# A change to a kernel

A Trainium2 kernel in Tile. Each change is traced through the code before it is run; then its result is given, and at the end why.

## The inputs

From the reference program:

~~~python
D_MODEL = 1024
BATCH = 1
SEQ = 256
DEPTH = 2
GRID_W = 64
CTX_LEN = 256
NORM_EPS = 1e-6
ML_WIDTH = D_MODEL
ML_HEADS = 4
ML_HD = ML_WIDTH // ML_HEADS
ML_CHUNK = 64
ML_M_INIT = -1e30
LRU_WIDTH = D_MODEL
LRU_BLOCKS = 16
LRU_BD = LRU_WIDTH // LRU_BLOCKS
LRU_CONV = 4
LRU_C = 8.0
RW_WIDTH = D_MODEL
RW_HD = 64
RW_HEADS = RW_WIDTH // RW_HD
RW_DECAY_RANK = 64
RW_ICLR_RANK = 64
RW_GATE_RANK = 128
RW_DECAY_SCALE = math.exp(-0.5)
RW_LN_EPS = 64e-5
FFN_HIDDEN = -(-8 * D_MODEL // (3 * 256)) * 256
N_BRANCHES = 3
RW_SPLITS = (RW_WIDTH, RW_WIDTH, RW_WIDTH, 2 * RW_DECAY_RANK, 2 * RW_ICLR_RANK, RW_GATE_RANK)
RW_SEG = 3 * RW_WIDTH + 2 * RW_DECAY_RANK + 2 * RW_ICLR_RANK + RW_GATE_RANK
IN_NAMES = ('ml_q', 'ml_k', 'ml_v', 'ml_o', 'ml_i', 'ml_f', 'lru_x', 'lru_gate', 'rw', 'merge')
IN_SPLITS = (ML_WIDTH, ML_WIDTH, ML_WIDTH, ML_WIDTH, 2 * ML_HEADS, 2 * ML_HEADS, LRU_WIDTH, LRU_WIDTH, RW_SEG, N_BRANCHES * D_MODEL)
IN_WIDTH = sum(IN_SPLITS)
~~~

The reference program's inputs, by name, type and shape:

~~~text
x: float32 [1, 256, 1024]
c: float32 [1, 1024]
ctx: float32 [1, 256, 1024]
c_ctx: float32 [1024]
w_mod: float32 [2, 1024, 6144]
b_mod: float32 [2, 6144]
norm1_w: float32 [2, 1024]
norm2_w: float32 [2, 1024]
w_in: float32 [2, 1024, 12688]
ml_ig_b: float32 [2, 2, 4]
ml_fg_b: float32 [2, 2, 4]
ml_norm_w: float32 [2, 1024]
lru_conv_w: float32 [2, 4, 1024]
lru_conv_b: float32 [2, 1024]
lru_gr_w: float32 [2, 2, 16, 64, 64]
lru_gr_b: float32 [2, 2, 1024]
lru_gi_w: float32 [2, 2, 16, 64, 64]
lru_gi_b: float32 [2, 2, 1024]
lru_lambda: float32 [2, 2, 1024]
rw_mu: float32 [2, 3456]
rw_decay0: float32 [2, 2, 1024]
rw_decay_up: float32 [2, 2, 64, 1024]
rw_iclr0: float32 [2, 2, 1024]
rw_iclr_up: float32 [2, 2, 64, 1024]
rw_gate_up: float32 [2, 128, 1024]
rw_k_k: float32 [2, 1024]
rw_k_a: float32 [2, 1024]
rw_r_k: float32 [2, 1024]
rw_ln_w: float32 [2, 1024]
rw_ln_b: float32 [2, 1024]
out_ml: float32 [2, 1024, 1024]
out_lru: float32 [2, 1024, 1024]
out_rw: float32 [2, 1024, 1024]
w_out: float32 [2, 1024, 1024]
w_ffn_in: float32 [2, 1024, 5632]
w_ffn_out: float32 [2, 2816, 1024]
final_norm_w: float32 [1024]
~~~

## The kernel

This version passes the check below. Parts that the changes do not touch are left out, as marked.

~~~python
import math
from contextlib import ExitStack
import numpy as np
import concourse.bacc as bacc
import concourse.bass as bass
import concourse.tile as tile
from concourse import mybir
from concourse.bass_utils import run_bass_kernel_spmd
F32 = mybir.dt.float32
F32R = mybir.dt.float32r
AF = mybir.ActivationFunctionType
ALU = mybir.AluOpType
AX = mybir.AxisListType
PSUM = bass.MemoryType.PSUM
# ... lines 15 to 18 left out
S = 256
T = 512
# ... lines 21 to 39 left out
DMR = 5000
# ... lines 41 to 52 left out
LAT = 60
# ... lines 54 to 81 left out
BLK = {n: i for i, n in enumerate(B_IN)}
# ... lines 83 to 118 left out
def layout(inp):
# ... lines 120 to 134 left out
    for l in range(L):
# ... lines 136 to 146 left out
        for j, s in enumerate(("ml_ig_b", "ml_fg_b")):
# ... lines 148 to 164 left out
        for p in range(8):
            for j, n in enumerate("rkv"):
                wb(f"{n}{p}", w[:, rwo + 1024 * j + 128 * p:rwo + 1024 * j + 128 * p + 128])
            wb(f"lx{p}", w[:, lxo + 128 * p:lxo + 128 * p + 128])
            wb(f"lg{p}", w[:, lxo + 1024 + 128 * p:lxo + 1024 + 128 * p + 128])
            for j, n in enumerate(("mq", "mk", "mv", "mo")):
                wb(f"{n}{p}", w[:, 1024 * j + 128 * p:1024 * j + 128 * p + 128])
            for b, n in enumerate(("out_ml", "out_lru", "out_rw")):
                wb(f"mg{b}_{p}", w[:, mgo + 1024 * b + 128 * p:mgo + 1024 * b + 128 * p + 128])
                wb(f"out{b}_{p}", f[n][l][:, 128 * p:128 * p + 128])
            wb(f"wo{p}", f["w_out"][l][:, 128 * p:128 * p + 128])
            for j, n in enumerate(("rw_decay_up", "rw_iclr_up")):
                for d in range(2):
                    m = f[n][l, d][:, 128 * p:128 * p + 128]
                    aux[l, p, :, 256 * j + 128 * d:256 * j + 128 * d + 128] = np.concatenate([m, m], 0)
            wB[l, p] = _blk(f["w_ffn_out"][l][:, 128 * p:128 * p + 128])
        for j in range(HC):
            wb(f"fg{j}", f["w_ffn_in"][l][:, 128 * j:128 * j + 128])
            wb(f"fu{j}", f["w_ffn_in"][l][:, HID + 128 * j:HID + 128 * j + 128])
        for j, s in enumerate(("lru_gr_w", "lru_gi_w")):
            a = f[s][l]
            lruw[l, :, :, :, j, :] = a.reshape(2, 8, 128, 64).transpose(2, 1, 0, 3)
    o["vecs"], o["wA"], o["wB"], o["wM"], o["aux"], o["gup"], o["lruw"] = vecs, wA, wB, f["w_mod"], aux, gup, lruw
    o["fnw"] = _cols(f["final_norm_w"])
    c = constants()
    o["cst"] = np.concatenate([c[n] for n, _ in CST], 1)
    return o
class KB:
    def __init__(self, tc, es, A):
        self.tc, self.nc, self.A, self.es = tc, tc.nc, A, es
        self.sd = "left"
        self.cst = self.pool("cst", 1)
        self.pw = self.pool("pw", 2)
        self.ps = self.pool("ps", 2, space=PSUM)
        self.dr = self.pool("dr", 2, space=DRAM)
        nc = self.nc
        c = self.cst.tile([128, NCST], F32, name="cst")
        nc.scalar.dma_start(out=c, in_=A["cst"])
        self.c = {n: c[:, o:o + k] for n, (o, k) in COFF.items()}
        self.ident = self.c["ident"]
        self.cost, self.cols, self.done = 0.0, 0.0, set()
        self.wx, self.nraw = None, 0
        self.now, self.free, self.locks = 0.0, {"V": 0.0, "S": 0.0}, set()
        self.one = self.cst.tile([128, 1], F32, name="one")
        nc.vector.memset(self.one, 1.0)
        self.mhalf = self.cst.tile([128, 1], F32, name="mhalf")
        nc.vector.memset(self.mhalf, -0.5)
    def pool(self, name, bufs, es=None, **kw):
        return (es or self.es).enter_context(self.tc.tile_pool(name=name, bufs=bufs, **{**({} if "space" in kw else {"reuse_waits": "tile"}), **kw}))
    def psum(self, tag, shape, bufs=None):
        return self.ps.tile(shape, F32, name=tag, tag=tag, bufs=bufs)
    def mm(self, n=T):
# ... lines 217 to 224 stand in the diff
        else:
            self.nc.tensor.matmul(out, x, ident, start=True, stop=True)
    def mmul(self, out, lhsT, rhs, start=True, stop=True, quads=False):
        self.nc.tensor.matmul(out, lhsT, rhs, start=start, stop=stop)
        m, n = 1, 1
        for v in lhsT.shape[1:]:
            m *= v
        for v in rhs.shape[1:]:
            n *= v
        if rhs.dtype == F32R:
            c = 0.45 * n + 2 if n >= 256 else 232
        elif m <= 32:
            c = 12 + 0.4 * n
        elif quads:
            c = 10 + 0.5 * n
        elif m <= 64:
            c = 26 + 0.9 * n
        else:
            c = 1.72 * n if n > 2 else 205
        self.cost += c
        self.cols += n * lhsT.shape[0] / 128
    def took(self, sw=SW):
        r = ("pe", self.cost + sw, self.cols)
        self.cost = self.cols = 0.0
        return r
    def op(self, e, cost, after=0.0):
        self.free[e] = max(self.free[e], self.since - (LAT if e == self.by else 0), after) + cost
        return self.free[e]
    def at(self, e, cost):
        t = self.op(e, cost)
        return ("on", t - SL, t + LAT, e)
    def end(self, e, cost):
        return ("at", self.op(e, cost) + LAT)
    def weave(self, tasks, cols):
        live = [[g, 0.0, None, False, 0.0, None] for g in tasks]
        fill = live[-1]
        self.now, recent = 0.0, []
        self.free = {"V": 0.0, "S": 0.0, "G": 0.0}
        tick, count, burst = TICK, 0.0, False
        def can(c):
            return c is None or (c[1] not in self.locks if c[0] == "lock" else c in self.done)
        eng = mybir.EngineType
        with self.tc.manual_schedule(engines={eng.PE, eng.SP, eng.DVE, eng.Activation, eng.Pool}):
            i = None
            while live:
                if i is None:
                    ok = [x for x in live if can(x[2])]
                    ready = [x for x in ok if x[1] <= self.now]
# ... lines 273 to 284 left out
                    elif fill in ready:
                        if sum(c for _, c in recent) < cols + (HYS if burst else -HYS):
                            i = fill
                        burst = i is fill
# ... lines 289 to 302 left out
                if k == "pe":
# ... lines 304 to 307 left out
                    if i is fill:
# ... lines 309 to 316 left out
                if k == "wait":
# ... lines 318 to 328 left out
    def split(self, hi, lo, x):
        n = x.shape[-1]
        for a in range(0, n, 512) if len(x.shape) == 2 else (None,):
            i = slice(None) if a is None else (slice(None), slice(a, min(a + 512, n)))
            self.nc.scalar.copy(hi[i], x[i])
            self.nc.vector.tensor_tensor(out=lo[i], in0=x[i], in1=hi[i].bitcast(F32), op=ALU.subtract)
    def rawtile(self):
        self.nraw += 1
        if self.wx is not None and self.nraw % (self.wxn + 2) >= 2:
            return self.wx.tile([128, 1024], F32, name="wx", tag="wx", bufs=self.wxn)
        return self.pw.tile([128, 1024], F32, name="wraw", tag="wraw", bufs=2)
    def more(self, es, n):
        self.wx, self.wxn = self.pool("wx", n, es, side=self.sd), n
# ... lines 342 to 347 left out
    def wpart(self, raw, i, n=512, pool=None):
        if pool is None:
# ... lines 350 to 360 left out
    def gemm(self, ps, w, a, t0=0, n=T, start=True, stop=True, koff=0, nk=KC):
# ... lines 362 to 368 left out
    def gemm2(self, pss, blocks, a, t0=0, hooks=None, pool=None, mid=None, raws=None):
        raws = raws or [self.wraw(self.A["wA"][b]) for b in blocks]
        ws = {}
        def run(ns, ks, t0, t1, first, last, hooks):
            for k in ks:
                for n in ns:
# ... lines 375 to 377 left out
                    for i, (x, y) in enumerate(((0, 1), (0, 0), (1, 0))):
                        self.nc.tensor.matmul(pss[n][:, t0:t1], w[x][:, k % 4], a[y][:, k, t0:t1], start=first and k == ks[0] and i == 0, stop=last and k == ks[-1] and i == 2)
                if k in hooks:
                    hooks[k]()
        if mid is not None:
# ... lines 383 to 386 left out
        if hooks is None:
# ... lines 388 to 391 left out
        for n in range(2):
            if pool is None:
                del ws[n, 0]
            run((n,), range(4), S, T, False, True, {})
    def products(self, jobs, h):
# ... lines 397 to 399 left out
        def part(n, i, first=False):
            hi, lo = (self.pw.tile([128, 512], F32R, name=x, tag=x, bufs=3) for x in ("whi", "wlo"))
            x = raw[n][:, 512 * i:512 * i + 512]
            self.nc.scalar.copy(hi, x)
# ... lines 404 to 417 left out
        for n, (_, t0, take) in enumerate(jobs):
# ... lines 419 to 421 left out
            for k in range(KC):
                if k % 4 == 0:
                    yield ("until", ("w", w_id, 2 * n + k // 4))
                for i, (x, y) in enumerate(((0, 1), (0, 0), (1, 0))):
                    self.mmul(ps[:, t0:], w[2 * n + k // 4][x][:, k % 4], h[y][:, k, t0:], start=k == 0 and i == 0, stop=k == KC - 1 and i == 2)
# ... lines 427 to 429 left out
                    if k == 4 and n + 2 < len(jobs):
                        raw.append(self.wraw(self.A["wA"][jobs[n + 2][0]], eng=self.nc.scalar))
                if k == 3:
                    while self.stores:
                        self.stores.pop(0)()
            yield ("aside", evac(n, ps), self.now + PED)
        yield ("until", ("evac", w_id, len(jobs) - 1))
        while self.stores:
            self.stores.pop(0)()
    def params(self, l):
        nc = self.nc
        v = self.cst.tile([128, NVEC], F32, name="vecs", tag="vecs", bufs=1)
        nc.scalar.dma_start(out=v, in_=self.A["vecs"][l])
        self.v = v
        d = self.cst.tile([128, 27 * 2 + 16 * 2 + 8 * 3 + 64], F32, name="dvec", tag="dvec", bufs=1)
        self.omm, self.hmu = d[:, 0:27], d[:, 27:54]
        nc.vector.tensor_scalar(self.omm, self.vec("mu"), -1.0, 1.0, ALU.mult, ALU.add)
        nc.vector.tensor_scalar(self.hmu, self.vec("mu"), 0.5, None, ALU.mult)
        self.hdec, self.hicl = d[:, 54:70], d[:, 70:86]
        nc.vector.tensor_scalar(self.hdec, self.vec("decay0"), 0.5, None, ALU.mult)
        nc.vector.tensor_scalar(self.hicl, self.vec("iclr0"), 0.5, None, ALU.mult)
        self.hka, self.omka, self.hnw = d[:, 86:94], d[:, 94:102], d[:, 102:110]
        nc.vector.tensor_scalar(self.hka, self.vec("k_a"), 0.5, None, ALU.mult)
        nc.vector.tensor_scalar(self.omka, self.vec("k_a"), -0.5, 1.0, ALU.mult, ALU.add)
        nc.vector.tensor_scalar(self.hnw, self.vec("ml_norm"), 0.5, None, ALU.mult)
        self.spn, self.spp = d[:, 110:126], d[:, 126:142]
        self.hgr, self.hgi = d[:, 142:158], d[:, 158:174]
        nc.vector.tensor_scalar(self.hgr, self.vec("gr_b"), 0.5, None, ALU.mult)
        nc.vector.tensor_scalar(self.hgi, self.vec("gi_b"), 0.5, None, ALU.mult)
    def vec(self, name, j=None):
        o, n = VOFF[name]
        if j is None:
            return self.v[:, o:o + n]
        return self.v[:, o + j:o + j + 1]
    def rw_pools(self, es):
        self.re = self.pool("re", 1, es, side=self.sd)
        self.rl = self.pool("rl", 1, es, side=self.sd)
    def shifted(self, ps, j, ns, out):
        nc = self.nc
        p3 = ps.rearrange("p (s t) -> p s t", s=ns)
        o3 = out.rearrange("p (s t) -> p s t", s=ns)
        nc.scalar.activation(out=o3, in_=p3, func=AF.Identity, scale=self.omm[:, j:j + 1])
        yield self.at("S", 686)
        for a, b in ((slice(1, S), slice(0, S - 1)), (slice(0, S - 1), slice(1, S))):
            nc.vector.scalar_tensor_tensor(out=o3[:, :, a], in0=p3[:, :, b], scalar=self.hmu[:, j:j + 1], in1=o3[:, :, a], op0=ALU.mult, op1=ALU.add)
            yield self.at("V", 748)
    def tmp(self, shape, tag="tmp", bufs=1):
        return self.re.tile(shape, F32, name=tag, tag=tag, bufs=bufs)
# ... lines 478 to 485 stand in the diff
        nc = self.nc
        V, SC = nc.vector, nc.scalar
        re, rl = self.re, self.rl
        self.low = {}
        for i, n in enumerate(("dd", "ad")):
            x, xd = (re.tile([128, T], F32, name=t, tag=t, bufs=2 if t == "th" else 1) for t in (("kap", "th"), ("bp", "ah"))[i])
            yield from self.shifted(pss[i], 24 + i, 2, x)
            if n == "dd":
                SC.activation(out=x, in_=x, func=AF.Tanh)
                yield self.at("S", 632)
            for d in range(2):
                nc.sync.dma_start(out=xd[64 - 64 * d:128 - 64 * d], in_=x[64 * d:64 * d + 64])
            yield ("wait", DMS)
            self.low[n] = []
            for d, (a, b) in enumerate(((x, xd), (xd, x))):
                hi = re.tile([128, T], F32R, name="lowhi", tag="al")
                st = rl.tile([128, T], F32R, name=f"{n}{d}")
                SC.copy(st[0:64], a[0:64])
                yield self.at("S", 619)
                SC.copy(hi[64:128], b[64:128])
                yield self.at("S", 617)
                V.tensor_tensor(out=st[64:128], in0=b[64:128], in1=hi[64:128].bitcast(F32), op=ALU.subtract)
                yield self.at("V", 689)
                self.low[n].append(st)
        self.done.add(("low", l))
    def rw_gd(self, l, t0):
        def take(ps):
            x = self.stage()
            yield from self.shifted(ps[:, t0:], 26, (T - t0) // S, x[:, t0:])
            self.nc.scalar.activation(out=x[:, t0:], in_=x[:, t0:], func=AF.Tanh, scale=0.5)
            yield self.at("S", 632)
            self.nc.vector.tensor_scalar(x[:, t0:], x[:, t0:], 0.5, 0.5, ALU.mult, ALU.add)
            yield self.at("V", 421)
            self.gd = self.rl.tile([128, 2, T], F32R, name="gd", tag="UV0", bufs=2)
            self.split(self.gd[:, 0, t0:], self.gd[:, 1, t0:], x[:, t0:])
            yield ("at", self.op("V", 693, self.op("S", 620) + LAT) + LAT)
            self.done.add(("gd", l))
            return None
        return ((l, BLK["gd"]), t0, take)
    def rw_gate(self, l, t0):
        nc = self.nc
        self.gate = self.dr.tile([128, KC, T], F32, name="gate")
        yield ("until", ("gd", l))
        raw = self.rl.tile([128, 1024], F32, name="gup", tag="bkT", bufs=2)
        nc.sync.dma_start(out=raw, in_=self.A["gup"][l])
        yield ("wait", 4500)
        w = [self.rl.tile([128, KC, 128], F32R, name="gw", tag=x, bufs=2) for x in ("UV0", "UV1")]
        for i in range(2):
            hi, lo = (x[:, 4 * i:4 * i + 4].rearrange("p k c -> p (k c)") for x in w)
            x = raw[:, 512 * i:512 * i + 512]
            nc.scalar.copy(hi, x)
# ... lines 537 to 540 left out
        for p in range(KC):
            gp = self.psum(("sc", "xy")[p % 2], [128, T], 1)
            for i, (v, g) in enumerate(((0, 1), (0, 0), (1, 0))):
                self.mmul(gp[:, t0:], w[v][:, p], self.gd[:, g, t0:], start=i == 0, stop=i == 2)
            yield self.took(SWL)
            if store:
                store()
                yield ("wait", GWT)
            y = self.rl.tile([128, T], F32, name="gy", tag="Y", bufs=2)
            nc.scalar.copy(y[:, t0:], gp[:, t0:])
# ... lines 551 to 554 left out
    def rw_proj(self, l, q, ctx_out):
# ... lines 556 to 566 left out
        for j in range(2):
            for i, n in enumerate("kvr"):
                yield job(j, i, n, (8, 16, 0)[i] + 2 * q + j, S if n == "r" and not ctx_out else 0)
    def rw_prep(self, l, u, ctx_out):
        nc = self.nc
        V, G, SC = nc.vector, nc.gpsimd, nc.scalar
# ... lines 573 to 584 left out
        PL = rl.tile([128, 2, 2, 8, 1], F32, name="PL", bufs=3)
# ... lines 586 to 588 left out
        def axsplit(x):
            ah, al = (re.tile([128, 512], F32R, name=n) for n in ("ah", "al"))
            SC.copy(ah, x)
# ... lines 592 to 595 left out
        def low(w, x, m):
            ps = self.sm([128, 2, S])
            for d in range(2):
                c = slice(256 * m + 128 * d, 256 * m + 128 * d + 128)
                self.mmul(ps[:, d], w[0][:, c], x[d][:, ts], True, False)
                self.mmul(ps[:, d], w[1][:, c], x[d][:, ts], False, True)
# ... lines 602 to 611 left out
            at = re.tile([128, 2, S], F32, name="at", bufs=2)
# ... lines 613 to 639 left out
        def rows(j, x):
# ... lines 641 to 663 left out
            yield ("at", self.free["V"] + LAT)
            return bk
        def chunks(bks, sc1):
            if u > 1:
                yield ("until", ("chain", l, u - 2))
            Am = rl.tile([128, 2, 2, 8, 64], F32, name="Am", bufs=2)
            for d in range(2):
                yield ("lock", "sm")
                pss = [self.sm([128, 8, 64]) for _ in range(2)]
                for c in range(8):
                    for j in range(2):
                        for hd in range(2):
                            R, o = slice(64 * hd, 64 * hd + 64), 64 * (hd ^ j)
                            self.mmul(pss[j][o:o + 64, c, 0:n], bks[j][R, d, c], kr[R, j, d, c, 0:n], quads=True)
                    yield self.took(0.0)
                mk = self.c["masks"][:, 64 * d:64 * d + n]
                for j in range(2):
                    V.tensor_tensor(out=Am[:, j, d, :, 0:n], in0=pss[j][:, :, 0:n], in1=mk[:, None, :].broadcast_to([128, 8, n]), op=ALU.mult)
                    self.op("V", 155 + 8.3 * n)
                self.locks.discard("sm")
                yield ("at", self.free["V"] + LAT)
            for j in range(2):
                for x in range(2):
                    for k in range(2 if BLOCKED[l] else 0):
                        b = 64 * x + 32 - 32 * j + 16 * k
                        nc.sync.dma_start(out=sc1[k, x, j].rearrange("q s t -> s q t"), in_=Am[b:b + 16, j, :, :, 16 * k:16 * k + 16].rearrange("p d c t -> p (d c) t"))
                    if not BLOCKED[l]:
                        b = 64 * x + 32 - 32 * j
                        nc.sync.dma_start(out=sc1[x, j].rearrange("q s t -> s q t"), in_=Am[b:b + 32, j, :, :, 0:32].rearrange("p d c t -> p (d c) t"))
            yield ("spawn", (self.rw_solve32, self.rw_solve16)[BLOCKED[l]](l, u, Am, sc1))
            yield ("spawn", self.rw_tok(l, u, ctx_out, bks, bp, v, dict(kr=kr, Am=Am, PL=PL)))
# ... lines 695 to 702 left out
        for b in range(4):
            self.mmul(ss[:, b], sq[:, b // 2, 128 * (b % 2):128 * (b % 2) + 128], self.c["bones"])
# ... lines 705 to 709 left out
        t = self.op("G", PW, t + LAT)
# ... lines 711 to 754 left out
    def rw_tok(self, l, u, ctx_out, bks, bp, v, unit):
        nc = self.nc
        V, G, SC = nc.vector, nc.gpsimd, nc.scalar
        rl = self.rl
        yo = bool(u % 2 or ctx_out)
        PL = unit["PL"]
        HJ = [(hd, j) for hd in range(2) for j in range(2)]
        R = [slice(64 * hd, 64 * hd + 64) for hd in range(2)]
        for j in range(2):
            G.tensor_tensor(out=bks[j], in0=bks[j], in1=PL[:, j].broadcast_to([128, 2, 8, 64]), op=ALU.mult)
            t = self.op("G", 1904, self.free["V"])
        vr = self.tmp([128, 8, 2, 32], "kt", 2)
        SC.copy(vr[:, ::-1, :, ::-1].rearrange("p c j t -> p j c t"), v.rearrange("p j (c t) -> p j c t", t=CH))
# ... lines 768 to 772 left out
        UV = [rl.tile([128, 2, 8, 64], F32, name=f"UV{j}", bufs=2) for j in range(2)]
        for d in range(2):
            yield ("lock", "sm")
            ps = self.sm([128, 8, 64])
            for c in range(8):
                for hd, j in HJ:
                    b = 64 * (hd ^ j) + 32 * j
                    x = vr[R[hd], c, j] if d else v[R[hd], j, CH * c:CH * c + CH]
                    self.mmul(ps[b:b + 32, c], x, self.ident[R[hd], R[hd]])
            yield self.took()
            for j in range(2):
                SC.copy(UV[j][:, d], ps)
# ... lines 785 to 789 left out
        if yo:
# ... lines 791 to 795 left out
            for hd in range(2):
                self.mmul(bps[R[hd]], self.c["bones"][:, hd:hd + 1].broadcast_to([128, 64]), bp)
# ... lines 798 to 802 left out
        yield ("at", t + LAT)
        bkT = rl.tile([128, 2, 2, 8, 64], F32, name="bkT", bufs=2)
        for d in range(2):
            yield ("lock", "sm")
            pss = [self.sm([128, 8, 64]) for _ in range(2)]
            for c in range(8):
                for j in range(2):
                    for hd in range(2):
                        o = 64 * (hd ^ j)
                        self.mmul(pss[j][o:o + 64, c], bks[j][R[hd], d, c], self.ident[R[hd], R[hd]], quads=True)
            yield self.took()
            for j in range(2):
                SC.copy(bkT[:, j, d], pss[j])
# ... lines 816 to 819 left out
        self.unit[u] = dict(unit, bkT=bkT, UV=UV, bv=bv)
# ... lines 821 to 825 left out
    def rw_load(self, l, ctx_out):
        nc, re = self.nc, self.re
        for u in range(8):
            q, s = u // 2, u % 2
            yo = bool(s or ctx_out)
            ts = slice(S * s, S * s + S)
            yield ("until", ("proj", l, q))
            if u:
                yield ("until", ("rows", l, u - 1))
            yield ("wait", 2500)
            kr = re.tile([128, 2, 2, S], F32, name="kr0")
            v = re.tile([128, 2, S], F32, name="v0", bufs=2)
            nc.sync.dma_start(out=kr[:, 0], in_=self.pd[q][:, 0, :, ts])
            x = self.rw_aux(l, 2 * q)
            if yo:
                nc.sync.dma_start(out=kr[:, 1], in_=self.pd[q][:, 2, :, ts])
            nc.sync.dma_start(out=v, in_=self.pd[q][:, 1, :, ts])
            self.loaded[u] = (kr[:, 0], kr[:, 1], v, x)
            yield ("wait", 3500)
            self.done.add(("load", l, u))
    def rw_solve16(self, l, u, Am, sc1):
        nc, V, G, SC, re = self.nc, self.nc.vector, self.nc.gpsimd, self.nc.scalar, self.re
        if u:
            yield ("until", ("solve", l, u - 1))
        yield ("wait", DMW)
        N = re.tile([128, 16, 16], F32, name="N")
        nc.sync.dma_start(out=N, in_=sc1.rearrange("k x h q s t -> (k x h q) s t"))
        yield ("wait", DML)
        et = re.tile([128, 64], F32, name="et")
        for i in range(1, 15):
            w = 15 - i
            tv = et[:, 0:i * w].rearrange("p (a b) -> p a b", b=w)
            G.tensor_tensor(out=tv, in0=N[:, 0:i, i:i + 1].broadcast_to([128, i, w]), in1=N[:, i:i + 1, i + 1:16].broadcast_to([128, i, w]), op=ALU.mult)
            yield ("on", self.op("G", 280 + 2.3 * i * w) - 1500)
            G.tensor_tensor(out=N[:, 0:i, i + 1:16], in0=N[:, 0:i, i + 1:16], in1=tv, op=ALU.subtract)
            yield ("on", self.op("G", 340 + 2.1 * i * w) - 1500)
        G.memset(N.rearrange("p s t -> p (s t)")[:, 0:256:17], -1.0)
        NT = re.tile([64, 16, 16], F32, name="NT")
        G.tensor_copy(NT, N[0:64].rearrange("p s t -> p t s"))
        yield ("on", self.op("G", 900) + LAT)
        sc2 = self.dr.tile([3, 2, 2, 16, 16, 16], F32, name="sc2")
        nc.sync.dma_start(out=sc2[0:2].rearrange("k x h q s t -> (k x h q) s t"), in_=N)
        nc.sync.dma_start(out=sc2[2].rearrange("x h q s t -> (x h q) s t"), in_=NT)
        yield ("wait", DML)
        PT = re.tile([128, 16, 16], F32, name="PT")
        HJ = [(x, j, 64 * x + 32 - 32 * j) for x in range(2) for j in range(2)]
        for x, j, b in HJ:
            nc.sync.dma_start(out=PT[b:b + 16], in_=sc2[2, x, j].rearrange("q s t -> s q t"))
# ... lines 874 to 880 stand in the diff
            for x, j, b in HJ:
                self.mmul(ps[b:b + 32, c], Am[b:b + 16, j, c // 8, c % 8, 0:32], PT[b:b + 16, c])
        yield self.took()
        Z = re.tile([128, 16, 16], F32, name="Z")
        SC.activation(out=Z, in_=ps, func=AF.Identity, scale=self.c["odd"])
        yield self.end("S", 420)
        ps = self.sm([128, 16, 16])
        for c in range(16):
            for x, j, b in HJ:
                self.mmul(ps[b:b + 16, c], Z[b:b + 32, c], Am[b:b + 32, j, c // 8, c % 8, 16:32])
        yield self.took()
        for x, j, b in HJ:
            o = Am[b:b + 16, j, :, :, 16:32]
            p = ps[b:b + 16].rearrange("p (d c) t -> p d c t", d=2)
            if j:
                SC.copy(o, p)
            else:
                V.tensor_copy(o, p)
            self.op("VS"[j], 420)
        self.locks.discard("sm")
        self.ready[u] = max(self.free[e] for e in "VS") + LAT
        self.done.add(("solve", l, u))
    def rw_solve32(self, l, u, Am, sc1):
        nc, G, re = self.nc, self.nc.gpsimd, self.re
        if u:
            yield ("until", ("solve", l, u - 1))
        yield ("wait", DMW)
        N = re.tile([64, 32, 32], F32, name="N")
        nc.sync.dma_start(out=N, in_=sc1.rearrange("x h q s t -> (x h q) s t"))
        yield ("wait", DML)
        et = re.tile([64, 256], F32, name="et")
        for i in range(1, 31):
            w = 31 - i
            tv = et[:, 0:i * w].rearrange("p (a b) -> p a b", b=w)
            G.tensor_tensor(out=tv, in0=N[:, 0:i, i:i + 1].broadcast_to([64, i, w]), in1=N[:, i:i + 1, i + 1:32].broadcast_to([64, i, w]), op=ALU.mult)
            yield ("on", self.op("G", 280 + 2.3 * i * w) - 1500)
            G.tensor_tensor(out=N[:, 0:i, i + 1:32], in0=N[:, 0:i, i + 1:32], in1=tv, op=ALU.subtract)
            yield ("on", self.op("G", 340 + 2.1 * i * w) - 1500)
        G.memset(N.rearrange("p s t -> p (s t)")[:, 0:1024:33], -1.0)
        yield ("on", self.op("G", 100) + LAT)
        sc2 = self.dr.tile([2, 2, 16, 32, 32], F32, name="sc2")
        nc.sync.dma_start(out=sc2.rearrange("x h q s t -> (x h q) s t"), in_=N)
        yield ("wait", DML)
        for hd in range(2):
            for j in range(2):
                b = 64 * hd + 32 - 32 * j
                nc.sync.dma_start(out=Am[b:b + 32, j, :, :, 0:32].rearrange("p d c t -> p (d c) t"), in_=sc2[hd, j].rearrange("q s t -> s q t"))
        self.ready[u] = max(self.now, self.since) + DMR
        self.done.add(("solve", l, u))
    def rw_chain(self, l, n, ctx_out, emit):
        nc = self.nc
        V, G, SC = nc.vector, nc.gpsimd, nc.scalar
# ... lines 933 to 940 left out
        q, s = n // 2, n % 2
        kr, Am, bkT, PL, UV = (u[x] for x in ("kr", "Am", "bkT", "PL", "UV"))
        Sp = self.state if s else None
        yo = bool(s or ctx_out)
        HJ = [(hd, j) for hd in range(2) for j in range(2)]
        R = [slice(64 * hd, 64 * hd + 64) for hd in range(2)]
        def X(hd, j):
            return R[hd ^ j]
        def U(hd, j):
            b = 64 * (hd ^ j) + 32 - 32 * j
            return slice(b, b + 32)
        def Q(hd, j):
            return slice(64 * hd + 32 * j, 64 * hd + 32 * j + 32)
        Y = rl.tile([128, 8, 64], F32, name="Y", bufs=2) if yo else None
        def tokens(i):
            x = self.psum("xy", [128, 2, 64], 1)
            one = i == 0 and Sp is None
            for d in range(2):
                for hd, j in HJ:
                    b = 64 * (hd ^ j) + 32 * j
                    v = slice(b, b + 32)
                    self.mmul(x[U(hd, j), d], Am[v, j, d, i, 0:32], UV[j][v, d, i], start=d == 0 or one, stop=one)
            return x
        x = tokens(0)
        yield self.took()
        for i in range(8):
            last = s == 1 and i == 7
            y = None
            if Sp is not None:
                for d in range(2):
                    for hd, j in HJ:
                        self.mmul(x[U(hd, j), d], kr[R[hd], j, d, i, 0:32], Sp[R[hd], j, d], start=False, stop=d == 1)
                yield self.took()
            xs = rl.tile([128, 2, 64], F32, name="xs", bufs=2)
            V.tensor_copy(xs, x)
            t = self.op("V", 288)
            if not last and Sp is not None:
                sd = rl.tile([128, 2, 2, 64], F32, name="sd")
                V.tensor_tensor(out=sd, in0=Sp, in1=PL[:, :, :, i].broadcast_to([128, 2, 2, 64]), op=ALU.mult)
                self.op("V", 527)
            if yo:
                if "sc" in self.locks:
                    yield ("lock", "sc")
                self.locks.add("sc")
                y = self.psum("sc", [128, 2, 64], 1)
                if Sp is not None:
                    for d in range(2):
                        for hd, j in HJ:
# ... lines 989 to 1007 stand in the diff
                yield self.took(0.0)
            yield ("at", max(self.free[e] for e in "VS") + LAT)
            Sn = None
            if not last:
                for d in range(2):
                    for j in range(2):
                        for hd in range(2):
                            self.mmul(sp[R[hd], j, d], bkT[X(hd, j), j, d, i], UV[j][X(hd, j), d, i], quads=True)
                yield self.took()
                Sn = rl.tile([128, 2, 2, 64], F32, name="Sn", bufs=2)
                if Sp is None:
                    V.tensor_copy(Sn, sp)
                else:
                    V.tensor_tensor(out=Sn, in0=sp, in1=sd, op=ALU.add)
            snt = self.op("V", 424) + LAT
            if yo:
                for d in range(2):
                    for hd, j in HJ:
                        self.mmul(y[Q(hd, j), d], Am[X(hd, j), j, d, i, 32:64], UV[j][X(hd, j), d, i], start=Sp is None, stop=Sp is None or d == 1)
                yield self.took()
                o = Y[:, i:8 - i:7 - 2 * i] if i < 4 else (Y[:, i:6 - i:7 - 2 * i] if i < 7 else Y[:, ::-7])
                if i < 4:
                    V.tensor_copy(o, y)
                else:
                    V.tensor_tensor(out=o, in0=y, in1=o, op=ALU.add)
                self.op("V", 282)
                self.locks.discard("sc")
            yield ("at", snt)
            Sp = Sn
        self.state = Sp
        self.done.add(("chain", l, n))
        if yo:
            if n > (0 if ctx_out else 1):
                yield ("until", ("tail", l, n - 1 if ctx_out else n - 2))
            yield ("spawn", self.rw_tail(l, n, Y, u["bv"], emit))
    def rw_tail(self, l, u, Y, bv, emit):
        nc = self.nc
        V, G, SC = nc.vector, nc.gpsimd, nc.scalar
        re = self.rl
        q, s = u // 2, u % 2
        m = re.tile([128, 8], F32, name="m")
        V.tensor_reduce(m, Y, AX.X, ALU.add)
        V.tensor_scalar(m, m, -1.0 / 64, None, ALU.mult)
        yield self.at("V", 950)
        V.tensor_tensor(out=Y, in0=Y, in1=m[:, :, None].broadcast_to([128, 8, 64]), op=ALU.add)
        yield self.at("V", 770)
        sq = re.tile([128, 8, 64], F32, name="ysq", tag="ysq")
        SC.activation(out=sq, in_=Y, func=AF.Square)
        yield self.at("S", 633)
        vr = re.tile([128, 8], F32, name="var")
        V.tensor_reduce(vr, sq, AX.X, ALU.add)
        V.tensor_scalar(vr, vr, 1.0 / 64, 64e-5, ALU.mult, ALU.add)
        yield self.at("V", 851)
        G.tensor_tensor(out=vr, in0=vr, in1=self.mhalf.broadcast_to([128, 8]), op=ALU.pow)
        yield ("on", self.op("G", 1738))
        V.tensor_tensor(out=Y, in0=Y, in1=vr[:, :, None].broadcast_to([128, 8, 64]), op=ALU.mult)
        ts = slice(S * s, S * s + S)
        gt = re.tile([128, 2, S], F32, name="gt", tag="ysq")
        nc.sync.dma_start(out=gt, in_=self.gate[:, 2 * q:2 * q + 2, ts])
        yield self.at("V", 910)
        yield ("wait", 2500)
        yield ("lock", "sc")
        yt = self.psum("sc", [128, 2, S], 1)
        for c in range(8):
            for hd in range(2):
                R = slice(64 * hd, 64 * hd + 64)
                self.mmul(yt[R, :, 32 * c:32 * c + 32], Y[:, c], self.ident[:, R])
# ... lines 1075 to 1079 left out
        self.locks.discard("sc")
# ... lines 1081 to 1095 left out
    def mod(self, l, mv, b, rounds, half=None):
        nc = self.nc
        for r in rounds:
            ps = self.psum("xy", [128, 256], 1)
            for k in range(KC):
                w = self.rawtile()
                src = self.A["wM"][l, 128 * k:128 * k + 128]
                if half is None:
# ... lines 1104 to 1116 left out
            for i in range(1 if half is None else 2):
                if half is None:
# ... lines 1119 to 1127 left out
    def norm_sum(self, x, k, t0, t1=T, pool=None, eng=None):
# ... lines 1129 to 1135 left out
        if k == KC - 2:
            self.nps = self.psum("sc", [128, T], 1)
# ... lines 1138 to 1142 left out
    def norm_steps(self, t0, t1=T):
        nc = self.nc
        V, G = nc.vector, nc.gpsimd
        b0, b1 = t0 // 128, t1 // 128
        row = self.stage()[0:1]
        V.tensor_scalar(row[:, t0:t1], self.nps[0:1, t0:t1], 1.0 / D, EPS, ALU.mult, ALU.add)
        yield
        rp = self.psum("sc", [128, 4], 1)
# ... lines 1151 to 1156 left out
        self.nrb = self.psum("sm", [128, T], 2)
        for b in range(b0, b1):
            nc.tensor.matmul(self.nrb[:, 128 * b:128 * b + 128], r[:, b:b + 1].broadcast_to([128, 128]), self.ident, start=True, stop=True)
    def norm(self, x, t0, t1, new, scale, shift, hh, hl, perm=False, ks=range(KC)):
        nc = self.nc
        V, G, SC = nc.vector, nc.gpsimd, nc.scalar
        rb = self.nrb
        ss = range(t0 // S, t1 // S)
        for i, k in enumerate(ks):
# ... lines 1166 to 1183 left out
    def normscale(self, nw, j, o=None, ks=slice(0, KC)):
        if o is None:
            o = self.cst.tile([128, KC, 2], F32, name="nsc", tag="nsc", bufs=2)
        sc = self.mv[:, j:j + 8]
        w = self.vec(nw)[:, :, None].broadcast_to([128, KC, 2])
        self.nc.vector.tensor_tensor(out=o[:, ks], in0=sc[:, ks], in1=w[:, ks], op=ALU.mult)
        self.nc.vector.tensor_tensor(out=o[:, ks], in0=o[:, ks], in1=w[:, ks], op=ALU.add)
        return o
    def spill(self, t0, out, func=None, scale=1.0):
        def take(ps):
            x = self.stage()
            if func is not None or scale != 1.0:
                self.nc.scalar.activation(out=x[:, t0:], in_=ps[:, t0:], func=func or AF.Copy, scale=scale)
            else:
                self.nc.scalar.copy(x[:, t0:], ps[:, t0:])
# ... lines 1199 to 1207 left out
    def lru_pools(self, es):
        self.l1 = self.pool("l1", 1, es, side=self.sd)
    def lru_setup(self, l):
        nc = self.nc
        V = nc.vector
# ... lines 1213 to 1219 left out
        V.tensor_tensor(out=z, in0=e, in1=den, op=ALU.mult)
        V.tensor_tensor(out=z2, in0=z, in1=z, op=ALU.mult)
# ... lines 1222 to 1225 left out
        V.tensor_tensor(out=acc, in0=acc, in1=z, op=ALU.mult)
        V.tensor_scalar(e, lam, -1.0, 0.0, ALU.mult, ALU.max)
        V.scalar_tensor_tensor(out=acc, in0=acc, scalar=2.0, in1=e, op0=ALU.mult, op1=ALU.add)
        V.tensor_scalar(self.spn, acc, -4.0, None, ALU.mult)
        V.tensor_scalar(self.spp, acc, 4.0, None, ALU.mult)
    def lru(self, l, g, src, ctx_out, yd):
        nc = self.nc
        V, G, SC = nc.vector, nc.gpsimd, nc.scalar
# ... lines 1234 to 1239 left out
        for jj in range(2):
# ... lines 1241 to 1260 left out
            for d in range(2):
                c = slice(8 * d + j, 8 * d + j + 1)
                z = []
                for w in range(2):
                    zp = self.sm([128, T])
                    for b in range(2):
                        R = slice(64 * b, 64 * b + 64)
                        nc.tensor.matmul(zp[R], lw[R, d, w], u[R], start=True, stop=True)
                    z.append(zp)
                R = l1.tile([128, T], F32, name="lz")
                SC.activation(out=R, in_=z[0], func=AF.Tanh, scale=0.5, bias=self.hgr[:, c])
                SC.activation(out=iu[:, jj, d], in_=z[1], func=AF.Tanh, scale=0.5, bias=self.hgi[:, c])
                SC.activation(out=a[:, jj, d], in_=R, func=AF.Exp, scale=self.spn[:, c], bias=self.spn[:, c])
                SC.activation(out=th[:, jj, d], in_=R, func=AF.Tanh, scale=self.spp[:, c], bias=self.spp[:, c])
# ... lines 1275 to 1279 left out
        SC.activation(out=th.rearrange(f), in_=th.rearrange(f), func=AF.Sqrt)
# ... lines 1281 to 1292 left out
    def ml_pools(self, es):
        self.m1 = self.pool("m1", 1, es, side=self.sd)
        self.m2 = self.pool("m2", 2, es, side=self.sd)
    def ml_gates(self, l, src):
        nc = self.nc
        V, SC = nc.vector, nc.scalar
        i, f, e, lf, Fc, G, on = (self.m2.tile([128, T], F32, name=f"W{x}", bufs=MB)[0:36] for x in ("00", "10", "01", "11", "02", "12", "03"))
# ... lines 1300 to 1304 left out
        SC.activation(out=e, in_=f, func=AF.Abs)
        SC.activation(out=e, in_=e, func=AF.Exp, scale=-1.0)
        SC.activation(out=e, in_=e, func=AF.Ln, bias=1.0)
        V.scalar_tensor_tensor(out=lf, in0=f, scalar=0.0, in1=e, op0=ALU.min, op1=ALU.subtract)
# ... lines 1309 to 1317 left out
        V.tensor_tensor(out=i, in0=i, in1=Fc, op=ALU.subtract)
        scan(G, i, ALU.max, -1e30)
        V.tensor_tensor(out=f, in0=Fc, in1=G, op=ALU.add)
        self.gsc = self.dr.tile([2, 4, T], F32, name="gsc")
        nc.sync.dma_start(out=self.gsc[0], in_=G[0:4])
        nc.sync.dma_start(out=self.gsc[1], in_=G[32:36])
        self.gT = self.m1.tile([128, 4, 36], F32, name="gT")
        self.em = self.m1.tile([128, 4, 36], F32, name="em")
        tp = self.sm([128, 2, 4, 36])
        for a, x in ((0, i), (1, f)):
            for bl in range(4):
                nc.tensor.transpose(tp[:, a, bl], x[:, 128 * bl:128 * bl + 128], self.ident[0:36, 0:36])
        V.tensor_copy(self.gT, tp[:, 0])
        SC.activation(out=self.em, in_=tp[:, 1], func=AF.Exp, scale=-1.0)
    def ml_head(self, l, hd, src, ctx_out, yd):
        nc = self.nc
        V, G, SC = nc.vector, nc.gpsimd, nc.scalar
        m1, m2 = self.m1, self.m2
        t0 = 0 if ctx_out else S
        Gb = m2.tile([128, 2, T], F32, name="Gb", bufs=MB)
        nc.sync.dma_start(out=Gb, in_=self.gsc[:, hd, :][None].broadcast_to([128, 2, T]))
        q, k, vT, og = (m2.tile([128, 2, T], F32, name=n, bufs=2) for n in ("mq", "mk", "mvT", "mog"))
        for n, (x, a) in enumerate(((q, t0), (k, 0), (vT, 0), (og, t0))):
            nc.sync.dma_start(out=x[:, :, a:], in_=src[:, n, 2 * hd:2 * hd + 2, a:])
        v = m2.tile([128, 4, 257], F32, name="mv", bufs=MB)
        G.memset(v[:, :, 256:257], 1.0)
        for b in range(4):
            ps = self.psum("sc", [128, 256], 1)
            for c in range(2):
                nc.tensor.transpose(ps[:, 128 * c:128 * c + 128], vT[:, c, 128 * b:128 * b + 128], self.ident)
            V.tensor_copy(v[:, b, 0:256], ps)
        P = [[None] * 4, [None] * 4]
        rng = [
            [[(0, 512)], [(128, 512)], [(256, 512)], [(384, 512)]],
            [[(0, 128), (256, 512)], [(0, 512)], [(256, 384)], [(256, 512)]],
        ]
        for sb in range(4):
            ts = max(t0, S if sb >= 2 else 0)
            ps = self.sm([128, T])
            for c in range(2):
                nc.tensor.matmul(ps[:, ts:], k[:, c, 128 * sb:128 * sb + 128], q[:, c, ts:], start=c == 0, stop=c == 1)
            for d in range(2):
                W = m2.tile([128, T], F32, name=f"W{d}{sb}", bufs=MB)
                row = 32 * d + hd
                for a, b in rng[d][sb]:
                    a = max(a, t0)
                    if a >= b:
                        continue
                    SC.activation(out=W[:, a:b], in_=Gb[:, d, a:b], func=AF.Exp, scale=-1.0, bias=self.gT[:, sb, row:row + 1])
                    dg = 128 * sb
                    if a <= dg < b:
                        sg = 1 if d == 0 else -1
                        G.affine_select(out=W[:, dg:dg + 128], in_=W[:, dg:dg + 128], pattern=[[sg, 128]], compare_op=ALU.is_ge, fill=0.0, base=0, channel_multiplier=-sg)
                    V.tensor_tensor(out=W[:, a:b], in0=ps[:, a:b], in1=W[:, a:b], op=ALU.mult)
# ... lines 1372 to 1383 stand in the diff
                row = 32 * d + hd
                V.tensor_scalar(rd[:, 2:3], ps[:, 256:257], -1.0, None, ALU.mult)
                V.scalar_tensor_tensor(out=rd[:, d:d + 1], in0=ps[:, 256:257], scalar=self.em[:, tb, row:row + 1], in1=rd[:, 2:3], op0=ALU.max, op1=ALU.max)
                V.reciprocal(rd[:, d:d + 1], rd[:, d:d + 1])
                num.append(ps)
            hT = m2.tile([128, 256], F32, name="hT")
            SC.mul(hT, num[0][:, 0:256], rd[:, 0:1])
            V.scalar_tensor_tensor(out=hT, in0=num[1][:, 0:256], scalar=rd[:, 1:2], in1=hT, op0=ALU.mult, op1=ALU.add)
            sq = m2.tile([128, 256], F32, name="hsq")
            SC.activation(out=sq, in_=hT, func=AF.Square, accum_out=rd[:, 2:3])
            V.tensor_scalar(rd[:, 2:3], rd[:, 2:3], 1.0 / 256, EPS, ALU.mult, ALU.add)
            G.tensor_tensor(out=rd[:, 3:4], in0=rd[:, 2:3], in1=self.mhalf, op=ALU.pow)
            V.tensor_scalar(hT, hT, rd[:, 3:4], None, ALU.mult)
            for c in range(2):
                nc.tensor.transpose(yp[c][:, 128 * tb:128 * tb + 128], hT[:, 128 * c:128 * c + 128], self.ident)
        for c in range(2):
            j = 2 * hd + c
            y = m2.tile([128, T], F32, name="my")
            SC.mul(y[:, t0:], yp[c][:, t0:], self.hnw[:, j:j + 1])
            V.scalar_tensor_tensor(out=y[:, t0:], in0=og[:, c, t0:], scalar=1.0, in1=y[:, t0:], op0=ALU.add, op1=ALU.mult)
            nc.sync.dma_start(out=yd[:, j, t0:], in_=y[:, t0:])
    def merge_load(self, yd, t0, pool):
        nc = self.nc
        res = ([], [])
        for k in range(KC):
            raw = pool.tile([128, T], F32, name="yraw", bufs=2)
            nc.sync.dma_start(out=raw[:, t0:], in_=yd[:, k, t0:])
            hi, lo = (pool.tile([128, T - t0], F32R, name=n, bufs=KC * T // (T - t0)) for n in ("yhi", "ylo"))
            self.split(hi, lo, raw[:, t0:])
            res[0].append(hi)
            res[1].append(lo)
        return res
    def gemm_l(self, ps, w, a, t0, t1):
        wh, wl = w
        i = 0
        for k in range(KC):
            for x, y in ((wh, a[1]), (wh, a[0]), (wl, a[0])):
                self.nc.tensor.matmul(ps, x[k], y[k][:, t0:t1], start=i == 0, stop=i == 3 * KC - 1)
                i += 1
    def merge(self, l, b, j, gd, y, t0, acc, first, pool):
        nc = self.nc
        g = pool.tile([128, T], F32, name="mgt", bufs=2)
        nc.sync.dma_start(out=g[:, t0:], in_=gd[:, b, j, t0:])
        po = self.mm()
        self.gemm_l(po[:, t0:], self.wblk(l, f"out{b}_{j}"), y, 0, T - t0)
        o = acc[:, j, t0:] if first else g[:, t0:]
        nc.vector.scalar_tensor_tensor(out=o, in0=g[:, t0:], scalar=1.0, in1=po[:, t0:], op0=ALU.add, op1=ALU.mult)
        if not first:
            nc.vector.tensor_tensor(out=acc[:, j, t0:], in0=acc[:, j, t0:], in1=o, op=ALU.add)
def hybrid_kernel(tc, A, out):
    nc = tc.nc
    with ExitStack() as es:
        K = KB(tc, es, A)
        V, SC = nc.vector, nc.scalar
# ... lines 1438 to 1456 left out
        with tc.manual_schedule(engines={eng.PE, eng.SP, eng.DVE, eng.Activation}) if ST else ExitStack():
# ... lines 1458 to 1460 left out
            for i, _ in enumerate(K.mod(0, mv, bm, range(1), 0)):
# ... lines 1462 to 1488 left out
        for l in range(L):
# ... lines 1490 to 1498 left out
            with ExitStack() as e1:
                K.sd = o
# ... lines 1501 to 1513 left out
                for hd in range(4):
                    for n, (w, a, f, sc) in enumerate((("mq", t0, None, 1.0), ("mk", 0, None, 1.0 / 16), ("mv", 0, None, 1.0), ("mo", t0, AF.Tanh, 0.5))):
                        for c in range(2):
                            fills.append(((l, BLK[f"{w}{2 * hd + c}"]), a, K.spill(a, mld[:, n, 2 * hd + c], f, sc)))
# ... lines 1518 to 1552 left out
            with ExitStack() as e1:
                K.sd = o
# ... lines 1555 to 1728 left out
~~~

## The check

Each version is built for the chip and then run in the instruction-level simulator with its race detector on. The run must end, and the outputs must be finite and agree with the reference within bounds. A version can fail by a data race, a semaphore race, a deadlock, NaN or inf, wrong values, a read of memory that it has not written, or a refusal by the build. The simulator fills memory that was never written with NaN and refuses most reads of bytes that still belong to an earlier tile. Tile gives a tile its slot at its first write; tiles of one tag take their slots in the order in which the code first writes them, while other ready work may be reordered; a deadlock over slots is found when the kernel is built.

## Change 1, to the kernel above

~~~diff
--- before.py
+++ after.py
@@ -217,8 +217,8 @@
         return self.psum("mm", [128, n], 2)
     def sm(self, shape):
         return self.psum("sm", shape, 2)
-    def two(self):
-        return self.psum("u2", [128, 2, T], 1)
+    def two(self, shapes=((128, T), (128, T))):
+        return [self.psum(f"u{i}", list(x), 1) for i, x in enumerate(shapes)]
     def tr(self, out, x, ident, hd):
         if hd == 0:
             self.nc.tensor.transpose(out, x, ident)
@@ -478,8 +478,7 @@
     def stage(self, n=T):
         return self.pw.tile([128, T], F32, name="stage", tag="stage", bufs=SB)
     def low_gemm(self, l, h, hooks=None, mid=None, raws=None):
-        ps = self.two()
-        pss = [ps[:, 0], ps[:, 1]]
+        pss = self.two()
         self.gemm2(pss, [(l, BLK[n]) for n in ("dd", "ad")], h, hooks=hooks, mid=mid, raws=raws)
         return pss
     def rw_low(self, l, pss):
@@ -874,7 +873,7 @@
             for k in range(2):
                 r = slice(b + 16 * k, b + 16 * k + 16)
                 nc.sync.dma_start(out=Am[r, j, :, :, 16 * k:16 * k + 16].rearrange("p d c t -> p (d c) t"), in_=sc2[k, x, j].rearrange("q s t -> s q t"))
-        yield ("wait", DMR)
+        yield ("wait", DMR + 1500)
         yield ("lock", "sm")
         ps = self.sm([128, 16, 16])
         for c in range(16):
@@ -989,19 +988,19 @@
                             self.mmul(y[Q(hd, j), d], kr[R[hd], j, d, i, 32:64], Sp[R[hd], j, d], start=d == 0, stop=False)
                     yield self.took(0.0)
             yield ("at", t + LAT)
-            u2 = self.two()
-            us, sp = (u2[:, :, 128 * a:128 * a + 128].rearrange("p j (d v) -> p j d v", v=64) for a in range(2))
+            us = self.two(((128, 6, 64), (128, 2, 64)))
+            sp = us[0][:, 2:6].rearrange("p (j d) v -> p j d v", d=2)
             for d in range(2):
                 for hd, j in HJ:
-                    self.mmul(us[U(hd, j), j, d], Am[U(hd, j), j, d, i, 0:32], xs[U(hd, j), d])
+                    self.mmul(us[j][U(hd, j), d], Am[U(hd, j), j, d, i, 0:32], xs[U(hd, j), d])
             yield self.took()
             for hd, j in HJ:
                 b = U(hd, j)
                 if j:
-                    SC.copy(UV[j][b, :, i], us[b, j])
+                    SC.copy(UV[j][b, :, i], us[j][b, 0:2])
                     self.op("S", 256)
                 else:
-                    V.tensor_copy(UV[j][b, :, i], us[b, j])
+                    V.tensor_copy(UV[j][b, :, i], us[j][b, 0:2])
                     self.op("V", 290)
             if i < 7:
                 x = tokens(i + 1)
@@ -1372,12 +1371,12 @@
                 P[d][sb] = W
         src = [[[0], [0, 1], [0, 1, 2], [0, 1, 2, 3]], [[0, 1], [1], [0, 1, 2, 3], [0, 1, 3]]]
         u2 = self.two()
-        yp = [self.psum("xy", [128, T], 1), u2[:, 0]]
+        yp = [self.psum("xy", [128, T], 1), u2[0]]
         for tb in range(t0 // 128, 4):
             num = []
             rd = m2.tile([128, 4], F32, name="rd")
             for d in range(2):
-                ps = self.psum("sc", [128, 257], 1) if d else u2[:, 1, 0:257]
+                ps = self.psum("sc", [128, 257], 1) if d else u2[1][:, 0:257]
                 lst = src[d][tb]
                 for n, sb in enumerate(lst):
                     nc.tensor.matmul(ps, P[d][sb][:, 128 * tb:128 * tb + 128], v[:, sb], start=n == 0, stop=n == len(lst) - 1)
~~~

### Trace

1. The hunks, in order.
- `two`: one PSUM tile of tag `u2`, `[128, 2, T]`, `bufs=1`, becomes two tiles of tags `u0` and `u1`, one buffer each, with shapes given by the caller.
- `low_gemm`: `pss` becomes that list of two `[128, 512]` tiles.
- `rw_solve16`: `("wait", DMR)` becomes `("wait", DMR + 1500)`, 5000 to 6500.
- `rw_chain`: `us[0]` is `[128, 6, 64]` (tag `u0`), `us[1]` is `[128, 2, 64]` (tag `u1`), and `sp` becomes `us[0][:, 2:6]`. The matmul outputs and copy sources are re-indexed.
- `ml_head`: `yp[1] = u2[0]` and the `d = 0` accumulator is `u2[1][:, 0:257]`.

2. PSUM space. A bank is 2048 bytes per partition, and tiles are padded to one bank. The printed tags held `mm` 2 banks, `sm` 2, `sc` 1, `xy` 1 and `u2` 2 (4096 bytes), 8 in all. After the change `u0` is sized to max(2048, 6·64·4 = 1536) = 2048 and `u1` to max(2048, 512) = 2048. The total is again 8 × 2048 = 16384 bytes, equal to the 16 KiB limit and not above it.

3. `low_gemm`. `pss[n][:, t0:t1]` now slices a tile where it sliced an access pattern, with the same `[128, 512]` shape and one bank per `n`. `shifted` calls `ps.rearrange(...)` on `pss[i]`. The same function calls `out.rearrange` on `x`, which is a plain `re.tile(...)`, and `rw_solve16` calls `N.rearrange` on a tile, so a tile supports the method. `rw_low` reads `pss[0]` and then `pss[1]`, and each tile is released after its own readers. That is a finer release than before and adds no new wait cycle.

4. `ml_head`. `yp[1]` fills the whole of `u0`; the transposes write columns `128*tb:128*tb+128`, 0:128 for `tb = 0` up to 384:512 for `tb = 3`. `u2[1][:, 0:257]` is 1028 bytes in `u1`, opened by `start=n == 0` on each `tb`. The reads `ps[:, 256:257]`, `num[0][:, 0:256]` and `yp[c][:, t0:]` all follow writes under the same tile. The banks hold what they held before. ScalarE reads `num[0]` in `u1` while VectorE reads `num[1]` in `sc`, which are different banks.

5. The longer wait. The yielded value feeds the timing model of `weave` and shifts the point at which this task's instructions are traced against other tasks. The next lines are `yield ("lock", "sm")` and `ps = self.sm(...)`, so the `sm` lock still brackets the use. The dependence of the matmuls on the DMAs into `Am` and `PT` comes from tile access tracking, not from the number. The scheduling branches of `weave` are left out.

6. The bank map in `rw_chain`. Before, `u2[:, j]` was bank `j`, with `us` in columns 0:128 and `sp` in columns 128:256 of each bank. So `sp[:, 0]` lay in bank 0 and `sp[:, 1]` in bank 1. Now `u0` holds `us[0][:, 0:2]` in columns 0:128, `sp[:, 0]` in 128:256 and `sp[:, 1]` in 256:384. The rearrange splits index 2:6 as `j = 2`, `d = 2`, giving `[128, 2, 2, 64]`, the shape of `Sn` and `sd`. Both values of `j` of `sp` now share one bank.

7. The `us` matmuls. `U(hd, j)` gives `U(0,0) = 32:64`, `U(1,0) = 96:128`, `U(0,1) = 64:96`, `U(1,1) = 0:32`. Input and output start at the same partition. In `u0` the row tiles 32 and 96 write quadrants 1 and 3; in `u1` the row tiles 64 and 0 write quadrants 2 and 0. No two row tiles meet in one bank and quadrant. The copies read `us[j][b, 0:2]`, shape `[32, 2, 64]`, exactly the bytes written for `d = 0, 1`. VectorE reads `u0` and ScalarE reads `u1`.

8. The `sp` matmuls, run by hand: `self.mmul(sp[R[hd], j, d], bkT[X(hd, j), j, d, i], UV[j][X(hd, j), d, i], quads=True)`, with `X(hd, j) = R[hd ^ j]`. For `d = 0`:
- `j=0, hd=0`: input rows 0:64, output partitions 0:64, columns 128:192.
- `j=0, hd=1`: input rows 64:128, output 64:128, columns 128:192.
- `j=1, hd=0`: input rows 64:128, output 0:64, columns 256:320.
- `j=1, hd=1`: input rows 0:64, output 64:128, columns 256:320.

For `d = 1` the same four follow at columns 192:256 and 320:384.

9. Do two row tiles now write one bank and quadrant? The first matmul (row tile 0) and the third (row tile 64) both write partitions 0:64, now both in `u0`. The second (row tile 64) and the fourth (row tile 0) both write partitions 64:128 of `u0`. Before, bank 0 took partitions 0:64 only from row tile 0 and 64:128 only from row tile 64, and bank 1 took the crossed pair. The Trainium skill, page "PSUM — Partial Sum Buffer", states that different row tiles cannot access one bank at the same time, that software must synchronize them, and that such writes of one tiling mode into one bank and quadrant raised the collision error; its rule is to guard PSUM by bank and quadrant, not by address. The Trainium skill, page "TensorE: Matmul & The Clock Gate", states that matmuls start and end in program order but that those on different row groups run overlapped, a few nanoseconds apart.

10. Does any line separate the first and third matmul? Tile gives two TensorE instructions queue order only, which does not cover row tiles. The two write disjoint columns, so no data dependence joins them. The third waits on ScalarE's copies into `UV[1]`, which orders it after ScalarE and not after the completion of the first matmul. For `d = 1` the `j = 0` matmuls follow the `j = 1` matmuls of `d = 0` with every input already waited for. `yield self.took()` comes after all eight. The block runs under `if not last`, which holds at `i = 0` of unit 0, at middle trips such as `i = 4`, and is skipped only at `s == 1, i == 7`. The conflict is in the instruction stream on nearly every trip.

11. Remaining places. Each `sp` matmul has `start=True, stop=True`; it clears written-bits, not data, and nothing accumulates in `u0`, so values survive. `V.tensor_copy(Sn, sp)` reads partitions 0:128, columns 128:384, all written by the eight matmuls. The tags `u0` and `u1` are taken together where `u2` was taken, and released after the `Sn` read and the ScalarE copies, so no slot cycle follows from the printed lines.

12. Weighing. Space, shapes, first reads and slots close in steps 2 to 7 and 11. One fault stands: the crossed `sp` matmuls from row tiles 0 and 64 write the same bank and quadrants of `u0` with queue order alone between them, first in unit 0 of layer 0. The forecast is a PSUM bank conflict reported as a data race. A refusal of the same pair at build time is the less likely form.

Verdict before the run: it fails with a data race (chance of passing: 22 in 100).

### Result

The version failed with a data race.

~~~text
PsumBankConflict: PSUM bank conflict (core 0): PE WRITE(u0_2338) and the earlier PE WRITE(u0_2338) both use PSUM bank 4, partitions 0-31, and nothing orders them: the earlier instruction is PE instruction #1227 and engine PE is only synchronized with PE instructions through #1193. PSUM collision: two Tensor Engine matmuls from different row tiles (stationary operands at SBUF partitions 0 and 64, tiling mode 64x64) write the same PSUM bank quadrant (partitions 0-63 and 0-63) without ordering. The PE array runs different row tiles of one tiling mode concurrently; on trn2 this is NRT error 1004 (PSUM_COLLISION) at 4 or more fp32 columns per matmul and silently wrong sums at 1-2 columns.
Prior Instruction I-2407 :  PE Matmult out=[dt.float32@u0_2338_set+128:[[384, 64], [1, 64]]] in=[dt.float32@UV0_1482_set:[[1024, 64], [1, 64]], dt.float32@bkT_1580_set:[[2048, 64], [1, 64]]] start_tensor_calc=True stop_tensor_calc=True tile_size=(64, 64) tile_position=(0, 0) 
Current Instruction I-2409 :  PE Matmult wait:S[Activation_49]>=196 out=[dt.float32@u0_2338_set+256:[[384, 64], [1, 64]]] in=[dt.float32@UV1_1483_set+65536:[[1024, 64], [1, 64]], dt.float32@bkT_1580_set+132096:[[2048, 64], [1, 64]]] start_tensor_calc=True stop_tensor_calc=True tile_size=(64, 64) tile_position=(64, 0) 
~~~

## Trying a fix

Step 9 found this fault. Prior `I-2407` writes `u0_2338` from row tile 0 at offset 128 (`j=0`); current `I-2409` writes it from row tile 64 at offset 256 (`j=1`). Its `Activation_49` wait covers no TensorE completion. Each `j` of `sp` needs its own bank.

~~~diff
--- before.py
+++ after.py
@@ -989,6 +989,6 @@
                     yield self.took(0.0)
             yield ("at", t + LAT)
-            us = self.two(((128, 6, 64), (128, 2, 64)))
-            sp = us[0][:, 2:6].rearrange("p (j d) v -> p j d v", d=2)
+            us = self.two(((128, 4, 64), (128, 4, 64)))
+            sp = [p[:, 2:4] for p in us]
             for d in range(2):
                 for hd, j in HJ:
@@ -1012,11 +1012,12 @@
                     for j in range(2):
                         for hd in range(2):
-                            self.mmul(sp[R[hd], j, d], bkT[X(hd, j), j, d, i], UV[j][X(hd, j), d, i], quads=True)
+                            self.mmul(sp[j][R[hd], d], bkT[X(hd, j), j, d, i], UV[j][X(hd, j), d, i], quads=True)
                 yield self.took()
                 Sn = rl.tile([128, 2, 2, 64], F32, name="Sn", bufs=2)
-                if Sp is None:
-                    V.tensor_copy(Sn, sp)
-                else:
-                    V.tensor_tensor(out=Sn, in0=sp, in1=sd, op=ALU.add)
+                for j in range(2):
+                    if Sp is None:
+                        V.tensor_copy(Sn[:, j], sp[j])
+                    else:
+                        V.tensor_tensor(out=Sn[:, j], in0=sp[j], in1=sd[:, j], op=ALU.add)
             snt = self.op("V", 424) + LAT
             if yo:
~~~

Tile `u0` takes partitions 0:64 of `sp` from row tile 0 only and `u1` from row tile 64 only, with 64:128 the other way round. The `us` matmuls come earlier, ordered through the copies into `UV`. Each tile needs 1024 bytes, so PSUM stays at eight banks. The two half writes fill all of `Sn`. The added VectorE instructions and the longer wait leave a small scheduling risk; left-out users of `two` are a smaller one. Chance of passing: 89 in 100.

The patched version passed the check.

The run confirms that the check ends clean with `sp` split by `j`; the patched version was not run on a chip. The patch cures the fault and gives up keeping all of `sp` in `u0` and writing `Sn` with one VectorE instruction. "Each `j` of `sp` needs its own bank" is stricter than the rule: one bank would also do with a wait that covers the earlier matmul's completion. `self.op("V", 424)` still prices one VectorE write of `Sn`, where two are issued. The cause's "covers no TensorE completion" is too strong: PE is "synchronized with PE instructions through #1193", only not through #1227. `DMR + 1500` was not tested alone.

## Why change 1 failed

The rule stands in the Trainium skill, "PSUM — Partial Sum Buffer": two different row tiles of one tiling mode must not write one bank and quadrant unsynchronized, and PSUM is to be guarded by bank and quadrant, not by address. In the kernel before the change, `u2[:, j]` protected the loop with one bank per `j`, so each partition half of a bank took its `sp` writes from one row tile. The failing version writes 64 columns per matmul, so a chip would be expected to raise error 1004 too (not run).

The trace in hindsight. Steps 8, 9 and 10 decided it and hold: the crossed rows, the shared quadrants, and a wait on ScalarE that does not reach the first matmul. The result settles step 12's doubt: the build did not refuse the pair. Step 9's second pair, on partitions 64:128, is not in the report, and the patched version separates it as well. Step 9's "only from row tile 0" is true of the `sp` matmuls alone: a `us` matmul from row tile 32 also writes partitions 32:64 of that bank, and the `sp` matmul there is ordered after it because it waits for the VectorE copy of `us` into `UV[0]`. Step 2 counted printed tags only; step 5 and step 11's slot argument were made without the left-out `weave` lines.

To carry over. When PSUM outputs are merged into one bank, list for each matmul its input start partition and its output partitions. Two different row tiles of one tiling mode writing the same quadrant of that bank need separate banks, or a wait that covers the earlier matmul's completion or an explicit drain between them, even at disjoint columns.
